# A change to a kernel

A Trainium2 kernel in Tile for eight cores. Each change is traced through the code before it is run; then its result is given, and at the end why.

## The inputs

From the reference program:

~~~python
D_MODEL = 1024
BATCH = 1
SEQ = 512
DEPTH = 1
CHUNK = 64
Q_BLOCK = 128
FOX_HEADS = 6
FOX_HEAD_DIM = 64
FOX_WIDTH = FOX_HEADS * FOX_HEAD_DIM
FOX_FORGET_BIAS_MEAN = 3.0
HGRN_HEADS = 4
HGRN_KEY_DIM = 128
HGRN_VAL_DIM = 96
HGRN_KEY_WIDTH = HGRN_HEADS * HGRN_KEY_DIM
HGRN_VAL_WIDTH = HGRN_HEADS * HGRN_VAL_DIM
CONV_CH = 256
CONV_WIDTH = 31
N_BRANCH = 3
BRANCH_WIDTH = FOX_WIDTH + HGRN_VAL_WIDTH + CONV_CH
D_FF = 2816
FFN_CONV_WIDTH = 3
EPS = 1e-6
IN_SIZES = (FOX_WIDTH, FOX_WIDTH, FOX_WIDTH, FOX_HEADS,
            HGRN_KEY_WIDTH, HGRN_KEY_WIDTH, HGRN_VAL_WIDTH, HGRN_VAL_WIDTH,
            CONV_CH, CONV_CH, N_BRANCH * D_MODEL)
IN_WIDTH = sum(IN_SIZES)
IN_SPLITS = tuple(int(v) for v in np.cumsum(IN_SIZES)[:-1])
kernel_name = "hybrid_fox_hgrn2_conformer_gated_trunk"
_first_inputs = setup_float32
_narrow_inputs = setup_float32
~~~

The reference program's inputs, by name, type and shape, before any split over the cores:

~~~text
x: bfloat16 [1, 512, 1024]
norm_mix_g: bfloat16 [1, 1024]
w_in: bfloat16 [1, 1024, 6534]
fox_forget_b: bfloat16 [1, 6]
fox_q_norm_g: bfloat16 [1, 64]
fox_k_norm_g: bfloat16 [1, 64]
hgrn_lb_logits: bfloat16 [1, 512]
hgrn_out_norm_g: bfloat16 [1, 96]
conv_dw_w: bfloat16 [1, 31, 256]
conv_dw_b: bfloat16 [1, 256]
conv_norm_g: bfloat16 [1, 256]
conv_norm_b: bfloat16 [1, 256]
gate_b: bfloat16 [1, 3072]
w_branch: bfloat16 [1, 1024, 1024]
w_out: bfloat16 [1, 1024, 1024]
norm_ffn_g: bfloat16 [1, 1024]
w_up: bfloat16 [1, 1024, 5632]
ffn_dw_w: bfloat16 [1, 3, 2816]
ffn_dw_b: bfloat16 [1, 2816]
w_down: bfloat16 [1, 2816, 1024]
~~~

## The kernel

This version passes the check below. Parts that the changes do not touch are left out, as marked.

~~~python
from contextlib import ExitStack
import numpy as np
import ml_dtypes
from concourse import mybir, bass
AF = mybir.ActivationFunctionType
ALU = mybir.AluOpType
AX = mybir.AxisListType
BF = mybir.dt.bfloat16
F32 = mybir.dt.float32
G = [list(range(8))]
EPS = 1e-6
PSUM = bass.MemoryType.PSUM
def input_shard_spec():
    return {}
def _consts():
    r = np.arange(128)
    u, t = r[:, None], r[None, :]
    ident = (u == t).astype(np.float32)
    dl, mk = [], []
    for h in (64, 32, 16, 8, 4, 2, 1):
        mid = (t // (2 * h)) * (2 * h) + h
        right = t >= mid
# ... lines 23 to 27 left out
    ones = np.ones((128, 128))
    neg = np.where(t > u, -1e30, 0.0)
    bd = np.tile(np.eye(32), (4, 1))
# ... lines 31 to 36 left out
def kernel(tc, ins, outs):
    nc = tc.nc
    out = outs[0]
    pid = nc.partition_id()
    half = pid % 2
# ... lines 42 to 51 left out
    V, S, T, P = nc.vector, nc.scalar, nc.tensor, nc.gpsimd
    def rsq(o, i, eps):
        S.activation(o, i, AF.Ln, bias=eps)
        S.activation(o, o, AF.Exp, scale=-0.5)
    def sig_log(o, x, e):
        S.activation(e, x, AF.Abs)
        S.activation(e, e, AF.Exp, scale=-1.0)
        S.activation(e, e, AF.Ln, bias=1.0)
        V.scalar_tensor_tensor(o, x, 0.0, e, ALU.min, ALU.subtract)
    def tt(o, a, b, op):
        return V.tensor_tensor(o, a, b, op)
    with tc.sbuf_pool(name="main", bufs=1) as sb:
        def tl(shape, dt, name, tag=None, bufs=1):
            return sb.tile(shape, dt, name=name, tag=tag or name, bufs=bufs)
        gsend = [tl([128, 8, 64], BF, f"gsend{n}") for n in range(3)]
        grecv = [tl([128, 8, 64], BF, f"grecv{n}") for n in range(3)]
        rrecv = tl([128, 8, 64], F32, "rrecv")
        csend, crecv = tl([32, 8, 64], BF, "csend"), tl([32, 8, 64], BF, "crecv")
        asend, arecv = tl([64, 8, 64], BF, "asend"), tl([64, 8, 64], BF, "arecv")
        bsend, brecv = tl([96, 8, 64], BF, "bsend"), tl([96, 8, 64], BF, "brecv")
        ssend, srecv = tl([128, 96], BF, "ssend"), tl([128, 8, 96], BF, "srecv")
        hsend = [tl([128, 2, 64], BF, f"hsend{i}") for i in range(4)]
# ... lines 74 to 79 left out
        SP = nc.sync
        E = mybir.EngineType
        stack = ExitStack()
        stack.enter_context(tc.manual_schedule(engines={E.PE, E.Activation, E.DVE, E.SP, E.Pool}))
        xsend = [tl([128, 2, 64], BF, f"xsend{i}") for i in range(4)]
        wz_h = tl([128, 8, 224], BF, "wz_h")
# ... lines 86 to 95 left out
        g8 = tl([8, 128], BF, "g8")
        gq, gk = tl([64, 1], BF, "gq"), tl([64, 1], BF, "gk")
        fb = tl([128, 1], BF, "fb")
        gho = tl([96, 1], BF, "gho")
        wrow = tl([40, 32], BF, "wrow")
        cb = tl([1, 4, 32], BF, "cb")
        gb = tl([128, 3], BF, "gb")
        lng, lnb = tl([128, 2], BF, "lng"), tl([128, 2], BF, "lnb")
        gffn = tl([128, 8], BF, "gffn")
        xm = tl([64, 1024], BF, "xm")
        wba, wbb, wbc = tl([128, 3, 1024], BF, "wba"), tl([96, 4, 1024], BF, "wbb"), tl([128, 2, 1024], BF, "wbc")
        wout = tl([128, 8, 1024], BF, "wout")
        wdn = tl([128, 3, 1024], BF, "wdn")
        MT = [(0, 128), (128, 128), (256, 96)]
        fw, fbb = tl([128, 3, 3], BF, "fw"), tl([128, 3], BF, "fbb")
        epst = tl([128, 1], F32, "epst")
        U = tl([128, 136], BF, "U")
        aug = tl([128, 4, 2, 66], BF, "aug")
        gcol = tl([66, 1], F32, "gcol")
        gbf = tl([128, 3], F32, "gbf")
        lgf, lbf = tl([128, 2], F32, "lgf"), tl([128, 2], F32, "lbf")
        zero = tl([128, 512], BF, "zero")
        id2 = tl([64, 64], BF, "id2")
        gate_scr = tl([1, 16], BF, "gate_scr")
        gate_n = [0]
        def load_after(t):
            n = gate_n[0]
            gate_n[0] += 1
            SP.dma_start(out=gate_scr[0:1, 2 * n:2 * n + 2], in_=t)
        S.dma_start(out=c_id[:], in_=d_a[:, 0:128])
        S.dma_start(out=g8[:], in_=ins["norm_mix_g"][0].rearrange("(k p) -> k p", p=128))
        SP.dma_start(out=xm[:], in_=x[bass.ds(pid * 64, 64), :])
        S.preload_act_table_set("natural_log_exp_and_others")
        def ldw(dst, off):
            SP.dma_start(out=dst, in_=w_in[:, :, bass.ds(off, dst.shape[2])])
        ldw(wz_h[:, :, 0:128], hb * 128 + 1670)
        for i in range(3):
            ldw(wz_a[:, :, i * 64:i * 64 + 64], ha * 64 + 384 * i)
        wb = ins["w_branch"][0]
        wo4 = ins["w_out"][0].rearrange("(k p) c -> p k c", p=128)
        def load_wout(i):
            SP.dma_start(out=wout[:, 2 * i:2 * i + 2, :], in_=wo4[:, 2 * i:2 * i + 2, :])
        gmf = tl([128, 8], F32, "gmf")
        V.memset(zero[:], 0.0)
        ident = c_id[:]
        dsuf = c_a[:, 0:128]
        ones = c_a[:, 128:256]
        negm = c_a[:, 256:384]
        bd = c_a[:, 384:416]
        dlev = c_a[:, 416:1440]
        V.memset(epst[:], EPS)
        V.memset(wrow[:], 0.0)
        V.memset(aug[:, :, 0, 64:66], 1.0)
# ... lines 149 to 153 left out
        ) as cc:
            sems = list(cc.sems)
            def send(dst, src, i, **kw):
                inc = cc.remote_dma_broadcast_einops(dst, src, remote_sem=sems[i], **kw)
                cc.wait_inc(sems[i], inc, acquire=[dst])
            A2A = "R p S f -> S p R f"
            with tc.tile_pool(name="psB", bufs=8, space=PSUM) as psm:
                def sm(dt=F32):
                    return psm.tile([128, 512 if dt == F32 else 1024], dt, tag="sm", name="sm")
                def warm(n, N=512):
                    w_ = sm()
                    for _ in range(n):
                        T.matmul(w_[:, 0:N], zero[:, 0:128], zero[:, 0:N], start=True, stop=True)
                def rows(k, r, n):
                    return hTp[k // 2][:, k % 2, r:r + n, :].rearrange("p R r -> p (R r)")
                def own(k, i, n=2):
                    return hTp[k // 2][:, k % 2, bass.ds(half * 4 + 2 * i, n), :].rearrange("p R r -> p (R r)")
                warm(4)
                pgm = sm(BF)
                T.transpose(pgm[:, 0:8], g8[:], ident[0:8, 0:8])
                warm(4)
                sqj = sb.tile([64, 1024], BF, name="sqj", tag="sqj", bufs=2)
                ssa, ssb = tl([64, 1], F32, "ssa"), tl([64, 1], F32, "ssb")
                S.activation(sqj[:, 0:512], xm[:, 0:512], AF.Square, scale=1.0 / 32.0, accum_out=ssa[:])
                V.tensor_tensor_reduce(sqj[:, 512:1024], xm[:, 512:1024], xm[:, 512:1024], 1.0 / 1024.0, EPS, ALU.mult, ALU.add, ssb[:])
                S.activation(ssa[:], ssa[:], AF.Ln, bias=ssb[:])
                S.activation(ssa[:], ssa[:], AF.Exp, scale=-0.5)
                S.copy(gmf[:], pgm[:, 0:8])
                xn = sb.tile([64, 1024], BF, name="xn", tag="xn", bufs=3)
                pt = [sm(BF), sm(BF)]
                for h in range(2):
                    V.tensor_scalar(xn[:, h * 512:(h + 1) * 512], xm[:, h * 512:(h + 1) * 512], ssa[:], None, ALU.mult)
                    for k in range(4):
                        T.transpose(pt[h][:, k * 64:(k + 1) * 64], xn[:, h * 512 + k * 128:h * 512 + (k + 1) * 128], ident[0:64, 0:64])
                for i in range(4):
                    tt(xsend[i][:], pt[i // 2][:, (i % 2) * 128:(i % 2 + 1) * 128].rearrange("p (k s) -> p k s", k=2),
                       gmf[:, 2 * i:2 * i + 2].unsqueeze(2).to_broadcast([128, 2, 64]), ALU.mult)
                    send(hTp[i][:], xsend[i][:], 21 + i, repeat="R p j r -> S p j R r")
                load_after(xsend[3][0:1, 0, 0:2])
                SP.dma_start(out=c_a[:], in_=d_a[:, 128:])
                ldw(wz_b[:, :, 0:1], ha + 1152)
                ldw(wz_b[:, :, 1:33], pid * 32 + 3206)
                ldw(wz_b[:, :, 33:65], pid * 32 + 2950)
                ldw(wz_q[:], hb * 128 + 1158)
                ldw(wz_h[:, :, 128:224], hb * 96 + 2182)
                ldw(wz_g[:], hb * 96 + 2566)
                SP.dma_start(out=c_f[:], in_=d_f[:, :])
                SP.dma_start(out=c_m[:], in_=d_m[:, :].rearrange("p (l t) -> p l t", l=8))
                ldw(wz_gl[:], pid * 384 + 3462)
                SP.dma_start(out=gho[:], in_=ins["hgrn_out_norm_g"][0:1, :].rearrange("a p -> p a"))
                SP.dma_start(out=gb[:], in_=ins["gate_b"][0, bass.ds(pid * 384, 384)].rearrange("(n c) -> c n", n=3))
                SP.dma_start(out=lng[:], in_=ins["conv_norm_g"][0].rearrange("(k p) -> p k", p=128))
                SP.dma_start(out=lnb[:], in_=ins["conv_norm_b"][0].rearrange("(k p) -> p k", p=128))
                SP.dma_start(out=gffn[:], in_=ins["norm_ffn_g"][0].rearrange("(k p) -> p k", p=128))
                SP.dma_start(out=wbc[:], in_=wb[768:1024, :].rearrange("(k p) c -> p k c", p=128))
                P.dma_start(out=fb[:], in_=ins["fox_forget_b"][0:1, bass.ds(ha, 1)].to_broadcast([128, 1]))
                P.dma_start(out=wrow[5:36, :], in_=ins["conv_dw_w"][0, :, bass.ds(pid * 32, 32)])
                P.dma_start(out=cb[:], in_=ins["conv_dw_b"][0:1, bass.ds(pid * 32, 32)].unsqueeze(1).to_broadcast([1, 4, 32]))
                P.dma_start(out=gq[:], in_=ins["fox_q_norm_g"][0:1, :].rearrange("a p -> p a"))
                P.dma_start(out=gk[:], in_=ins["fox_k_norm_g"][0:1, :].rearrange("a p -> p a"))
                P.memset(U[:], 0.0)
                P.memset(bsend[:], 0.0)
                P.dma_start(out=flag[:], in_=d_fl[bass.ds(pid, 1), :].rearrange("a p -> p a"))
                zs = tl([128, 4, 192], F32, "zs")
                zbs = tl([128, 4, 65], F32, "zbs")
# ... lines 219 to 224 left out
                def hf_mm(k):
                    for i in range(2):
                        T.matmul(hf[:, i, :], own(k, i), wz_h[:, k, 0:128], start=k == 0 and i == 0, stop=k == 7 and i == 1)
                def za_mm(k):
                    for t in range(4):
                        T.matmul(pz[t // 2][:, (t % 2) * 192:(t % 2 + 1) * 192], rows(k, 2 * t, 2), wz_a[:, k, :],
                                 start=k == 0 and t % 2 == 0, stop=k == 7 and t % 2 == 1)
# ... lines 232 to 240 left out
                S.activation(ex[:], hf, AF.Abs)
                S.activation(ex[:], ex[:], AF.Exp, scale=-1.0)
                S.activation(ex[:], ex[:], AF.Ln, bias=1.0)
                kT_h, qT_h = tl([128, 256], BF, "kT_h"), tl([128, 256], BF, "qT_h")
                lfb = tl([128, 2, 128], BF, "lfb")
# ... lines 246 to 250 left out
                HG = [tl([128, 31, 128], BF, f"HG{i}") for i in range(2)]
# ... lines 252 to 256 left out
                def h_exp(i):
                    pe = [sm(), sm()]
                    pes.append(pe)
                    for h in range(2):
                        T.matmul(pe[h][:], lfb[:, i, :], dlev[:, h * 512:(h + 1) * 512], start=True, stop=True)
                def h_exp_a(i):
                    for h in range(2):
                        S.activation(Eb[i][:, 4 * h:4 * h + 4, :], pes[i][h][:].rearrange("p (l t) -> p l t", l=4), AF.Exp)
                def h_ks(i, eng):
                    kb = kT_h[:, i * 128:(i + 1) * 128]
                    eng.tensor_tensor(ks[i], Eb[i][:, 0:7, :], kb.unsqueeze(1).to_broadcast([128, 7, 128]), ALU.mult)
                def h_qs(i, eng):
                    qb = qT_h[:, i * 128:(i + 1) * 128]
                    eng.tensor_tensor(qs[i], Eb[i], qb.unsqueeze(1).to_broadcast([128, 8, 128]), ALU.mult)
                def h_score(i):
                    qb = qT_h[:, i * 128:(i + 1) * 128]
                    kb = kT_h[:, i * 128:(i + 1) * 128]
                    pa = [sm(), sm()]
                    for l in range(8):
                        if l < 7:
                            T.matmul(pa[l // 4][:, (l % 4) * 128:(l % 4 + 1) * 128], ks[i][:, l, :], qs[i][:, l, :], start=True, stop=True)
                        else:
                            T.matmul(pa[l // 4][:, (l % 4) * 128:(l % 4 + 1) * 128], kb, qb, start=True, stop=True)
                    return pa
                def h_mask(i, pa, a=0, b=8):
                    tt(Am[i][:, a:b, :], pa[a // 4][:].rearrange("p (l t) -> p l t", l=4), c_m[:, a:b, :], ALU.mult)
                def sq_half(h):
                    S.activation(sqk[:, 2 * h:2 * h + 2, :], zs[:, 2 * h:2 * h + 2, 0:128], AF.Square, scale=0.125)
                def sq_red(h):
                    V.tensor_reduce(rqk[:, 4 * h:4 * h + 4], sqk[:, 2 * h:2 * h + 2, :].rearrange("p t (a d) -> p (t a) d", a=2), AX.X, ALU.add)
# ... lines 287 to 351 left out
                def hg_mm(a, b):
                    for k in range(a, b):
                        T.matmul(phg[0:96, 0:256], wz_g[:, k, :], own(k, 0, 4), start=k == 0, stop=k == 7)
# ... lines 355 to 363 left out
                hgl = tl([96, 256], F32, "hgl")
                S.activation(hge[:], hgz[:], AF.Abs)
                S.activation(hge[:], hge[:], AF.Exp, scale=-1.0)
                S.activation(hge[:], hge[:], AF.Ln, bias=1.0)
                kend = tl([128, 2, 128], BF, "kend")
                P.tensor_tensor(kend[:], kn[:], es[:], ALU.mult)
                V.tensor_scalar(aug[:, :, 1, 64], pc[:, 0:4], -1.0, None, ALU.mult)
                V.scalar_tensor_tensor(aug[:, :, 1, 65], pc[:, 0:4], -1.0, aug[:, :, 1, 64], ALU.mult, ALU.subtract)
                un = tl([128, 4, 32], BF, "un")
                tt(un[:], zbs[:, :, 33:65], sg[:], ALU.mult)
                V.scalar_tensor_tensor(gcol[0:64, :], gq[:], 0.125, gk[:], ALU.mult, ALU.mult)
                ptr = [sm(BF), sm(BF)]
                for a in range(2):
                    for t in range(4):
                        T.transpose(ptr[a][0:66, t * 128:(t + 1) * 128], aug[:, t, a, :], ident)
                qT, kT = tl([66, 512], BF, "qT"), tl([66, 512], BF, "kT")
                V.tensor_scalar(qT[:], ptr[0][0:66, 0:512], gcol[:], None, ALU.mult)
                S.copy(kT[:], ptr[1][0:66, 0:512])
                h_mask(0, pa0, 0, 4)
                pu = sm()
                for t in range(4):
                    for q in range(4):
                        T.matmul(pu[32 * q:32 * q + 32, t * 32:(t + 1) * 32], un[:, t, :], ident[:, q:128:4], start=True, stop=True)
                S.copy(U[:, 8:136], pu[:, 0:128])
                KV = tl([128, 96], F32, "KV")
                Sb = tl([128, 2, 96], BF, "Sb")
                pst = sm()
                for i in range(2):
                    T.matmul(pst[:, i * 96:(i + 1) * 96], kend[:, i, :], hib[:, i, :], start=True, stop=True)
                S.copy(KV[:], pst[:, 0:96])
                vb = tl([128, 4, 64], BF, "vb")
                P.tensor_copy(vb[:], zs[:, :, 128:192])
                V.scalar_tensor_tensor(ssend[:], KV[:], Eb[1][:, 7, 127:128], pst[:, 96:192], ALU.mult, ALU.add)
                send(srecv[:], ssend[:], 16, repeat="R p f -> S p R f")
                load_after(ssend[0:1, 0:2])
                SP.dma_start(out=wba[:], in_=wb[0:384, :].rearrange("(k p) c -> p k c", p=128))
                pgs = {}
                def gmm(n, a, b):
                    if a == 0:
                        pgs[n] = sm()
                    for k in range(a, b):
                        T.matmul(pgs[n][:, 0:512], wz_gl[:, k, n * 128:(n + 1) * 128], rows(k, 0, 8), start=k == 0, stop=k == 7)
                def gate_f(n, dve=False):
                    if dve:
                        V.tensor_scalar(gsend[n][:], pgs[n][:, 0:512].rearrange("p (s r) -> p s r", s=8), gbf[:, n:n + 1], None, ALU.add)
                        return
                    S.activation(gsend[n][:], pgs[n][:, 0:512].rearrange("p (s r) -> p s r", s=8), AF.Identity, bias=gb[:, n:n + 1])
                def gate_s(n):
                    send(grecv[n][:], gsend[n][:], (2, 17, 18)[n], rearrange=A2A)
                nm = [tl([128, 1], F32, f"nm{q}") for q in range(4)]
                rsum = [tl([128, 1], F32, f"rsum{q}") for q in range(4)]
                def at_s(qt):
                    N = (qt + 1) * 128
                    ps = sm()
                    T.matmul(ps[:, 0:N], qT[:, qt * 128:N], kT[:, 0:N], start=True, stop=False)
                    T.matmul(ps[:, qt * 128:N], ident, negm, start=False, stop=True)
                    V.tensor_reduce(nm[qt][:], ps[:, 0:N], AX.X, ALU.max, negate=True)
                    Pr = tl([128, 512], BF, f"Pr{qt}")
                    S.activation(Pr[:, 0:N], ps[:, 0:N], AF.Exp, bias=nm[qt][:], accum_out=rsum[qt][:])
                    return Pr
                def at_t(qt, Pr, eng):
                    N = (qt + 1) * 128
                    pp = sm(BF)
                    for j in range(qt + 1):
                        T.transpose(pp[:, j * 128:(j + 1) * 128], Pr[:, j * 128:(j + 1) * 128], ident)
                    PT = tl([128, 512], BF, f"PT{qt}")
                    (S.copy if eng is S else V.tensor_copy)(PT[:, 0:N], pp[:, 0:N])
                    V.reciprocal(rsum[qt][:], rsum[qt][:])
                    return PT
                def at_o(qt, PT):
                    po2 = sm()
                    for j in range(qt + 1):
                        T.matmul(po2[:, 0:64], PT[:, j * 128:(j + 1) * 128], vb[:, j, :], start=j == 0, stop=j == qt)
                    on = sb.tile([128, 64], BF, name="on", tag="on", bufs=2)
                    V.tensor_scalar(on[:], po2[:, 0:64], rsum[qt][:], None, ALU.mult)
                    return on
                def at_f(qt, on):
                    pot = sm(BF)
                    T.transpose(pot[0:64, 0:128], on[:], ident)
                    V.tensor_copy(asend[:, 2 * qt:2 * qt + 2, :], pot[0:64, 0:128].rearrange("p (s r) -> p s r", s=2))
                wup = ins["w_up"][0].rearrange("(k p) c -> p k c", p=128)
                gmm(0, 0, 1)
                Pr3 = at_s(3)
                Pr2 = at_s(2)
                Pr1 = at_s(1)
                Pr0 = at_s(0)
                h_qs(1, V)
                gmm(0, 1, 5)
                PT3 = at_t(3, Pr3, V)
                pcv = sm()
                for m in range(9):
                    T.matmul(pcv[:, 0:128], wdg[:, 4 * m:4 * m + 4, :].rearrange("p g c -> p (g c)"), U[:, m:m + 128], start=m == 0, stop=False)
                T.matmul(pcv[:, 0:128], cb[:].rearrange("a g c -> a (g c)"), ones[0:1, :], start=False, stop=True)
                h_mask(0, pa0, 4, 8)
                PT2 = at_t(2, Pr2, S)
                gmm(0, 5, 8)
                for g in range(4):
                    S.copy(csend[:].rearrange("c s (t g) -> c g s t", g=4)[:, 3 - g, :, :],
                           pcv[32 * g:32 * g + 32, 0:128].rearrange("p (s t) -> p s t", s=8))
                send(crecv[:], csend[:], 0, rearrange=A2A)
                load_after(csend[0:1, 0, 0:2])
                SP.dma_start(out=wbb[:], in_=wb[384:768, :].rearrange("(k p) c -> p k c", p=96))
                load_wout(0)
                P.tensor_scalar(id2[:], ident[0:64, 0:64], 2.0, None, ALU.mult)
                P.tensor_copy(lgf[:], lng[:])
                P.tensor_copy(lbf[:], lnb[:])
                gate_f(0)
                gate_s(0)
                pa1 = h_score(1)
                PT1 = at_t(1, Pr1, V)
                on3 = at_o(3, PT3)
                V.tensor_scalar(Sb[:, 0, :], srecv[:, prev, :].rearrange("p a f -> p (a f)"), flag[:], None, ALU.mult)
                V.scalar_tensor_tensor(Sb[:, 1, :], Sb[:, 0, :], Eb[0][:, 7, 127:128], KV[:], ALU.mult, ALU.add)
                PT0 = at_t(0, Pr0, S)
                h_mask(1, pa1, 0, 4)
                on2 = at_o(2, PT2)
                h_mask(1, pa1, 4, 8)
                po = sm()
                poi = po[0:96, 0:256]
                def hout(i):
                    o_ = po[0:96, i * 128:(i + 1) * 128]
                    for l in range(8):
                        T.matmul(o_, hib[:, i, :], Am[i][:, l, :], start=l == 0, stop=False)
                    T.matmul(o_, Sb[:, i, :], qs[i][:, 7, :], start=False, stop=True)
                hout(0)
                at_f(3, on3)
                on1 = at_o(1, PT1)
                at_f(2, on2)
                on0 = at_o(0, PT0)
                gmm(2, 0, 2)
                hout(1)
                at_f(1, on1)
                sqo = tl([96, 256], BF, "sqo")
                S.activation(sqo[:], poi, AF.Square, scale=float(96 ** -0.5))
                at_f(0, on0)
                send(arecv[:], asend[:], 1, rearrange=A2A)
                load_after(asend[0:1, 0, 0:2])
                load_wout(1)
                for m, (o, n) in enumerate(MT):
                    SP.dma_start(out=fw[0:n, m, :], in_=ins["ffn_dw_w"][0, :, bass.ds(pid * 352 + o, n)].rearrange("t c -> c t"))
                    SP.dma_start(out=fbb[0:n, m:m + 1], in_=ins["ffn_dw_b"][0:1, bass.ds(pid * 352 + o, n)].rearrange("a c -> c a"))
                gmm(2, 2, 3)
                pms = sm()
                T.matmul(pms[0:96, 0:256], ones[0:96, 0:96], sqo[:], start=True, stop=True)
                yc = tl([128, 2, 64], BF, "yc")
                for q in range(4):
                    V.tensor_copy(yc[32 * q:32 * q + 32, :, :], crecv[:, q:8:4, :])
                ycq = tl([128, 2, 64], BF, "ycq")
                tt(ycq[:], yc[:], yc[:], ALU.mult)
                rs = tl([96, 256], F32, "rs")
                S.activation(rs[:], pms[0:96, 0:256], AF.Ln, bias=epst[0:96, :])
                V.scalar_tensor_tensor(hgl[:], hgz[:], 0.0, hge[:], ALU.min, ALU.subtract)
                V.scalar_tensor_tensor(rs[:], rs[:], -0.5, hgl[:], ALU.mult, ALU.add)
                gmm(2, 3, 5)
                S.activation(rs[:], rs[:], AF.Exp)
                pl = sm()
                for i in range(2):
                    T.matmul(pl[:, 0:64], ones, yc[:, i, :], start=i == 0, stop=i == 1)
                for i in range(2):
                    T.matmul(pl[:, 64:128], ones, ycq[:, i, :], start=i == 0, stop=i == 1)
                gmm(2, 5, 8)
                hgs = tl([96, 256], F32, "hgs")
                V.scalar_tensor_tensor(hgs[:], hgz[:], gho[:], poi, ALU.mult, ALU.mult)
                tt(bsend[:, bass.ds(half * 4, 4), :], hgs[:].rearrange("p (s r) -> p s r", s=4),
                   rs[:].rearrange("p (s r) -> p s r", s=4), ALU.mult)
                send(brecv[:], bsend[:], 3, rearrange=A2A)
                mu = tl([128, 64], F32, "mu")
                V.tensor_scalar(mu[:], pl[:, 0:64], 1.0 / 256.0, None, ALU.mult)
                mu2 = tl([128, 64], F32, "mu2")
                tt(mu2[:], mu[:], mu[:], ALU.mult)
                var = tl([128, 64], F32, "var")
                V.scalar_tensor_tensor(var[:], pl[:, 64:128], 1.0 / 256.0, mu2[:], ALU.mult, ALU.subtract)
                V.tensor_scalar(var[:], var[:], 0.0, None, ALU.max)
                rsq(var[:], var[:], epst[:])
                yl = tl([128, 2, 64], F32, "yl")
                tt(yl[:], yc[:], mu[:].unsqueeze(1).to_broadcast([128, 2, 64]), ALU.subtract)
                gate_f(2)
                gate_s(2)
                load_after(gsend[2][0:1, 0, 0:2])
                load_wout(2)
                tt(yl[:], yl[:], var[:].unsqueeze(1).to_broadcast([128, 2, 64]), ALU.mult)
                for i in range(2):
                    V.tensor_scalar(yl[:, i, :], yl[:, i, :], lgf[:, i:i + 1], lbf[:, i:i + 1], ALU.mult, ALU.add)
                ye = tl([128, 2, 64], F32, "ye")
                ys = tl([128, 2, 64], F32, "ys")
                sig_log(ys[:], yl[:], ye[:])
                S.activation(ys[:], ys[:], AF.Exp)
                S.preload_act_table_set("silu_and_others")
                ycs = tl([128, 2, 64], BF, "ycs")
                tt(ycs[:], yl[:], ys[:], ALU.mult)
                gmm(1, 0, 8)
                ya = tl([128, 3, 64], BF, "ya")
                V.tensor_copy(ya[0:64, :, :], arecv[:, 0:6:2, :])
                V.tensor_copy(ya[64:128, :, :], arecv[:, 1:6:2, :])
                bsel = tl([96, 4, 64], BF, "bsel")
                tt(bsel[:], brecv[:, 0:8:2, :], brecv[:, 1:8:2, :], ALU.add)
                V.tensor_copy(gbf[:], gb[:])
                gate_f(1, True)
                gate_s(1)
                load_after(gsend[1][0:1, 0, 0:2])
                wug = tl([128, 8, 352], BF, "wug", "HG0")
                wuv = tl([128, 8, 352], BF, "wuv", "HG1")
                load_wout(3)
                SP.dma_start(out=wug[:], in_=wup[:, :, bass.ds(pid * 352, 352)])
                def v8(ap):
                    return ap.rearrange("p (j r) -> p j r", j=8)
                gt = tl([128, 8, 3, 64], BF, "gt")
                gtf = gt[:].rearrange("p R i r -> p (R i) r")
                for n in range(3):
                    S.activation(gt[:, :, n, :], grecv[n][:], AF.Tanh, scale=0.5)
                S.preload_act_table_set("natural_log_exp_and_others")
                pA, pC, pB = sm(), sm(), sm()
                for j in range(8):
                    for i in range(3):
                        T.matmul(pA[:, j * 64:(j + 1) * 64], wba[:, i, j * 128:(j + 1) * 128], ya[:, i, :], start=i == 0, stop=i == 2)
                pX = [sm(), sm()]
                for j in range(8):
# ... lines 581 to 591 left out
                def gmul(o, n, pp, i):
                    j0 = (i - 8 * n) % 3
                    V.scalar_tensor_tensor(o[:, j0:8:3, :], gtf[:, 8 * n + j0:8 * n + 8:3, :], 1.0, v8(pp[:, 0:512])[:, j0:8:3, :], ALU.add, ALU.mult)
                for i in range(2):
                    gmul(m2, 0, pA, i)
# ... lines 597 to 599 left out
                gmul(m1, 2, pC, 2)
                tt(m1[:], m1[:], m2[:], ALU.add)
                for i in range(2):
                    gmul(m3, 1, pB, i)
                gmul(m3, 1, pB, 2)
                for h in range(2):
                    hs = slice(4 * h, 4 * h + 4)
                    tt(mg[:, hs, :], m1[:, hs, :], m3[:, hs, :], ALU.add)
                warm(3)
                pS = sm()
                x2b = tl([128, 8, 64], BF, "x2b")
                sq2 = tl([128, 8, 64], BF, "sq2")
                def v4(ap):
                    return ap.rearrange("p (j r) -> p j r", j=4)
# ... lines 614 to 618 left out
                for h in range(4):
                    V.scalar_tensor_tensor(hsend[h][:], v4(pX[h // 2][:, 0:256])[:, 2 * (h % 2):2 * (h % 2) + 2, :], 0.5,
                                           gffn[:, 2 * h:2 * h + 2].unsqueeze(2).to_broadcast([128, 2, 64]), ALU.mult, ALU.mult)
                    send(hrecv[h][:], hsend[h][:], 4 + h, repeat="R p j r -> S p R j r")
                for h in range(2):
                    hs = slice(4 * h, 4 * h + 4)
                    S.activation(sq2[:, hs, :], v4(pX[h][:, 0:256]), AF.Square, scale=1.0 / 64.0)
                    for j in range(4 * h, 4 * h + 4):
                        T.matmul(pS[:, 0:64], ones, sq2[:, j, :], start=j == 0, stop=j == 7)
                r2 = tl([128, 64], F32, "r2")
                rsq(r2[:], pS[:, 0:64], epst[:])
                send(rrecv[:], r2[:], 19, repeat="R p r -> S p R r")
                S.preload_act_table_set("silu_and_others")
                for h in range(2):
                    V.tensor_scalar(x2b[:, 4 * h:4 * h + 4, :], v4(pX[h][:, 0:256]), 0.5, None, ALU.mult)
                send(x2r[:], x2b[:], 20, rearrange="R p S r -> S p R r")
                load_after(x2b[0:1, 0, 0:2])
                SP.dma_start(out=wuv[:], in_=wup[:, :, bass.ds(pid * 352 + 2816, 352)])
                SP.dma_start(out=wdn[:, 0:2, :], in_=ins["w_down"][0, bass.ds(pid * 352, 256), :].rearrange("(k p) c -> p k c", p=128))
                SP.dma_start(out=wdn[0:96, 2, :], in_=ins["w_down"][0, bass.ds(pid * 352 + 256, 96), :])
                fwf = tl([128, 3, 3], F32, "fwf")
                for m, (o, n) in enumerate(MT):
                    P.tensor_copy(fwf[0:n, m, :], fw[0:n, m, :])
                dsend = [tl([128, 8, 128], BF, f"dsend{i}", f"hTp{i}") for i in range(4)]
                pgt = [sm() for _ in range(3)]
                pvt = [sm() for _ in range(3)]
                hid = tl([128, 3, 512], BF, "hid", "wz_h")
                def up(p_, w, m, ks_):
                    o, n = MT[m]
                    for k in ks_:
                        T.matmul(p_[0:n, :], w[:, k, o:o + n], hrecv[k // 2][:, :, k % 2, :], start=k == 0, stop=k == 7)
# ... lines 650 to 653 left out
                s1ra = tl([128, 3, 512], F32, "s1ra", "wz_gl")
                gss = [tl([128, 512], F32, f"gs{m}", ("sqj", "sqj", "wz_q")[m], (2, 2, 1)[m]) for m in range(3)]
                def conv_g(m):
                    o, n = MT[m]
                    c1 = tl([128, 512], F32, f"c1{m}", "xn", 3)
                    tt(gss[m][0:n, :], pgt[m][0:n, :], rr[0:n, :], ALU.mult)
                    S.activation(c1[0:n, :], gss[m][0:n, :], AF.Identity, scale=fwf[0:n, m, 2:3], bias=fbb[0:n, m:m + 1])
                    c1s.append(c1)
                def conv_b(m):
                    o, n = MT[m]
                    g_, c1 = gss[m], c1s[m]
                    V.scalar_tensor_tensor(c1[0:n, 1:], g_[0:n, 0:511], fw[0:n, m, 1:2], c1[0:n, 1:], ALU.mult, ALU.add)
                    V.scalar_tensor_tensor(c1[0:n, 2:], g_[0:n, 0:510], fw[0:n, m, 0:1], c1[0:n, 2:], ALU.mult, ALU.add)
                    s1 = sb.tile([128, 512], BF, name="s1", tag="s1", bufs=2)
                    S.activation(s1[0:n, :], c1[0:n, :], AF.Silu)
                    s1r = s1ra[:, m, :]
                    P.tensor_tensor(s1r[0:n, :], s1[0:n, :], rr[0:n, :], ALU.mult)
                    s1s.append(s1r)
                for m in range(3):
# ... lines 673 to 676 left out
                conv_b(2)
                for m, (o, n) in enumerate(MT):
                    up(pvt[m], wuv, m, range(0, 8))
                    tt(hid[0:n, m, :], pvt[m][0:n, :], s1s[m][0:n, :], ALU.mult)
                def down(t):
                    pd = [sm(), sm()]
                    for ms in ((0, 1), (2,)):
                        for c in range(2):
                            for m in ms:
                                n = MT[m][1]
                                T.matmul(pd[c][:], hid[0:n, m, t * 128:(t + 1) * 128], wdn[0:n, m, c * 512:(c + 1) * 512], start=m == 0, stop=m == 2)
                    for c in range(2):
                        (V.tensor_copy if c else S.copy)(dsend[t][:, 4 * c:4 * c + 4, :], pd[c][:].rearrange("p (s f) -> p s f", s=4))
                    send(drecv[t][:], dsend[t][:], 8 + t, rearrange=A2A)
                def owner(t):
                    pf = sm()
                    o_ = pf[:, 0:128]
                    T.matmul(o_, x2r[:, 2 * t:2 * t + 2, :].rearrange("p R r -> p (R r)"), ident, start=True, stop=False)
                    for r in range(8):
                        T.matmul(o_, ident, drecv[t][:, r, :], start=False, stop=r == 7)
                    V.tensor_copy(osend[t][:], o_)
                    send(orecv[t][:], osend[t][:], 12 + t, repeat="R p f -> S p R f")
                    SP.dma_start(out=out[0][t * 128:(t + 1) * 128, :].rearrange("p (R f) -> p R f", R=8), in_=orecv[t][:])
                down(0)
                down(1)
# ... lines 702 to 712 left out
~~~

## The check

Each version is built for the chip and then run in the instruction-level simulator with its race detector on. The run must end, and the outputs must be finite and agree with the reference within bounds. A version can fail by a data race, a semaphore race, a deadlock, NaN or inf, wrong values, a read of memory that it has not written, or a refusal by the build. The simulator fills memory that was never written with NaN and refuses most reads of bytes that still belong to an earlier tile. Tile gives a tile its slot at its first write; tiles of one tag take their slots in the order in which the code first writes them, while other ready work may be reordered; a deadlock over slots is found when the kernel is built. The race detector takes semaphore waits and drains, with what follows from them, as order. Queue order serves between TensorE's matmuls and transposes, except in the row-tile case below; on another engine it does not order a compute instruction's write after an earlier compute instruction's read, whatever the distance. It also counts as data races, when nothing orders them, two engines on one PSUM bank and 32-partition quadrant, reads included; two matmuls from different row tiles of one tiling mode into one bank and quadrant; and two Pool instructions in which different Q7 cores both read or both write the same 16 partitions, the cores being counted from each operand's start partition. A wait on an engine's compute instruction covers its earlier compute instructions. Most reads of SBUF or PSUM bytes last written under another tensor's name are refused, padding included.

## Change 1, to the kernel above

~~~diff
--- before.py
+++ after.py
@@ -99,21 +99,20 @@
         gho = tl([96, 1], BF, "gho")
         wrow = tl([40, 32], BF, "wrow")
         cb = tl([1, 4, 32], BF, "cb")
-        gb = tl([128, 3], BF, "gb")
-        lng, lnb = tl([128, 2], BF, "lng"), tl([128, 2], BF, "lnb")
-        gffn = tl([128, 8], BF, "gffn")
+        vrow = tl([15, 128], BF, "vrow")
+        vcol = tl([128, 15], F32, "vcol")
+        gffn, lgf, lbf, gbf = vcol[:, 0:8], vcol[:, 8:10], vcol[:, 10:12], vcol[:, 12:15]
         xm = tl([64, 1024], BF, "xm")
         wba, wbb, wbc = tl([128, 3, 1024], BF, "wba"), tl([96, 4, 1024], BF, "wbb"), tl([128, 2, 1024], BF, "wbc")
         wout = tl([128, 8, 1024], BF, "wout")
         wdn = tl([128, 3, 1024], BF, "wdn")
         MT = [(0, 128), (128, 128), (256, 96)]
-        fw, fbb = tl([128, 3, 3], BF, "fw"), tl([128, 3], BF, "fbb")
+        frow = tl([4, 352], BF, "frow")
+        fcol = tl([128, 3, 4], F32, "fcol")
         epst = tl([128, 1], F32, "epst")
         U = tl([128, 136], BF, "U")
         aug = tl([128, 4, 2, 66], BF, "aug")
         gcol = tl([66, 1], F32, "gcol")
-        gbf = tl([128, 3], F32, "gbf")
-        lgf, lbf = tl([128, 2], F32, "lgf"), tl([128, 2], F32, "lbf")
         zero = tl([128, 512], BF, "zero")
         id2 = tl([64, 64], BF, "id2")
         gate_scr = tl([1, 16], BF, "gate_scr")
@@ -201,11 +200,12 @@
                 SP.dma_start(out=c_m[:], in_=d_m[:, :].rearrange("p (l t) -> p l t", l=8))
                 ldw(wz_gl[:], pid * 384 + 3462)
                 SP.dma_start(out=gho[:], in_=ins["hgrn_out_norm_g"][0:1, :].rearrange("a p -> p a"))
-                SP.dma_start(out=gb[:], in_=ins["gate_b"][0, bass.ds(pid * 384, 384)].rearrange("(n c) -> c n", n=3))
-                SP.dma_start(out=lng[:], in_=ins["conv_norm_g"][0].rearrange("(k p) -> p k", p=128))
-                SP.dma_start(out=lnb[:], in_=ins["conv_norm_b"][0].rearrange("(k p) -> p k", p=128))
-                SP.dma_start(out=gffn[:], in_=ins["norm_ffn_g"][0].rearrange("(k p) -> p k", p=128))
+                SP.dma_start(out=vrow[0:8, :], in_=ins["norm_ffn_g"][0].rearrange("(k p) -> k p", p=128))
+                SP.dma_start(out=vrow[8:10, :], in_=ins["conv_norm_g"][0].rearrange("(k p) -> k p", p=128))
+                SP.dma_start(out=vrow[10:12, :], in_=ins["conv_norm_b"][0].rearrange("(k p) -> k p", p=128))
+                SP.dma_start(out=vrow[12:15, :], in_=ins["gate_b"][0, bass.ds(pid * 384, 384)].rearrange("(n c) -> n c", n=3))
                 SP.dma_start(out=wbc[:], in_=wb[768:1024, :].rearrange("(k p) c -> p k c", p=128))
+                SP.dma_start(out=wba[:, 0:1, :], in_=wb[0:128, :].rearrange("(k p) c -> p k c", p=128))
                 P.dma_start(out=fb[:], in_=ins["fox_forget_b"][0:1, bass.ds(ha, 1)].to_broadcast([128, 1]))
                 P.dma_start(out=wrow[5:36, :], in_=ins["conv_dw_w"][0, :, bass.ds(pid * 32, 32)])
                 P.dma_start(out=cb[:], in_=ins["conv_dw_b"][0:1, bass.ds(pid * 32, 32)].unsqueeze(1).to_broadcast([1, 4, 32]))
@@ -396,7 +396,7 @@
                 V.scalar_tensor_tensor(ssend[:], KV[:], Eb[1][:, 7, 127:128], pst[:, 96:192], ALU.mult, ALU.add)
                 send(srecv[:], ssend[:], 16, repeat="R p f -> S p R f")
                 load_after(ssend[0:1, 0:2])
-                SP.dma_start(out=wba[:], in_=wb[0:384, :].rearrange("(k p) c -> p k c", p=128))
+                SP.dma_start(out=wba[:, 1:3, :], in_=wb[128:384, :].rearrange("(k p) c -> p k c", p=128))
                 pgs = {}
                 def gmm(n, a, b):
                     if a == 0:
@@ -407,7 +407,7 @@
                     if dve:
                         V.tensor_scalar(gsend[n][:], pgs[n][:, 0:512].rearrange("p (s r) -> p s r", s=8), gbf[:, n:n + 1], None, ALU.add)
                         return
-                    S.activation(gsend[n][:], pgs[n][:, 0:512].rearrange("p (s r) -> p s r", s=8), AF.Identity, bias=gb[:, n:n + 1])
+                    S.activation(gsend[n][:], pgs[n][:, 0:512].rearrange("p (s r) -> p s r", s=8), AF.Identity, bias=gbf[:, n:n + 1])
                 def gate_s(n):
                     send(grecv[n][:], gsend[n][:], (2, 17, 18)[n], rearrange=A2A)
                 nm = [tl([128, 1], F32, f"nm{q}") for q in range(4)]
@@ -447,7 +447,10 @@
                 Pr2 = at_s(2)
                 Pr1 = at_s(1)
                 Pr0 = at_s(0)
+                pv = sm(BF)
+                T.transpose(pv[:, 0:15], vrow[:], ident[0:15, 0:15])
                 h_qs(1, V)
+                V.tensor_copy(vcol[:], pv[:, 0:15])
                 gmm(0, 1, 5)
                 PT3 = at_t(3, Pr3, V)
                 pcv = sm()
@@ -465,18 +468,17 @@
                 SP.dma_start(out=wbb[:], in_=wb[384:768, :].rearrange("(k p) c -> p k c", p=96))
                 load_wout(0)
                 P.tensor_scalar(id2[:], ident[0:64, 0:64], 2.0, None, ALU.mult)
-                P.tensor_copy(lgf[:], lng[:])
-                P.tensor_copy(lbf[:], lnb[:])
                 gate_f(0)
                 gate_s(0)
                 pa1 = h_score(1)
                 PT1 = at_t(1, Pr1, V)
                 on3 = at_o(3, PT3)
+                on2 = at_o(2, PT2)
                 V.tensor_scalar(Sb[:, 0, :], srecv[:, prev, :].rearrange("p a f -> p (a f)"), flag[:], None, ALU.mult)
+                h_mask(1, pa1, 0, 4)
+                PT0 = at_t(0, Pr0, S)
+                on1 = at_o(1, PT1)
                 V.scalar_tensor_tensor(Sb[:, 1, :], Sb[:, 0, :], Eb[0][:, 7, 127:128], KV[:], ALU.mult, ALU.add)
-                PT0 = at_t(0, Pr0, S)
-                h_mask(1, pa1, 0, 4)
-                on2 = at_o(2, PT2)
                 h_mask(1, pa1, 4, 8)
                 po = sm()
                 poi = po[0:96, 0:256]
@@ -486,47 +488,30 @@
                         T.matmul(o_, hib[:, i, :], Am[i][:, l, :], start=l == 0, stop=False)
                     T.matmul(o_, Sb[:, i, :], qs[i][:, 7, :], start=False, stop=True)
                 hout(0)
-                at_f(3, on3)
-                on1 = at_o(1, PT1)
-                at_f(2, on2)
-                on0 = at_o(0, PT0)
-                gmm(2, 0, 2)
-                hout(1)
-                at_f(1, on1)
-                sqo = tl([96, 256], BF, "sqo")
-                S.activation(sqo[:], poi, AF.Square, scale=float(96 ** -0.5))
-                at_f(0, on0)
-                send(arecv[:], asend[:], 1, rearrange=A2A)
-                load_after(asend[0:1, 0, 0:2])
-                load_wout(1)
-                for m, (o, n) in enumerate(MT):
-                    SP.dma_start(out=fw[0:n, m, :], in_=ins["ffn_dw_w"][0, :, bass.ds(pid * 352 + o, n)].rearrange("t c -> c t"))
-                    SP.dma_start(out=fbb[0:n, m:m + 1], in_=ins["ffn_dw_b"][0:1, bass.ds(pid * 352 + o, n)].rearrange("a c -> c a"))
-                gmm(2, 2, 3)
-                pms = sm()
-                T.matmul(pms[0:96, 0:256], ones[0:96, 0:96], sqo[:], start=True, stop=True)
                 yc = tl([128, 2, 64], BF, "yc")
                 for q in range(4):
                     V.tensor_copy(yc[32 * q:32 * q + 32, :, :], crecv[:, q:8:4, :])
                 ycq = tl([128, 2, 64], BF, "ycq")
                 tt(ycq[:], yc[:], yc[:], ALU.mult)
-                rs = tl([96, 256], F32, "rs")
-                S.activation(rs[:], pms[0:96, 0:256], AF.Ln, bias=epst[0:96, :])
-                V.scalar_tensor_tensor(hgl[:], hgz[:], 0.0, hge[:], ALU.min, ALU.subtract)
-                V.scalar_tensor_tensor(rs[:], rs[:], -0.5, hgl[:], ALU.mult, ALU.add)
-                gmm(2, 3, 5)
-                S.activation(rs[:], rs[:], AF.Exp)
+                at_f(3, on3)
+                at_f(2, on2)
+                on0 = at_o(0, PT0)
+                hout(1)
+                sqo = tl([96, 256], BF, "sqo")
+                S.activation(sqo[:], poi, AF.Square, scale=float(96 ** -0.5))
                 pl = sm()
                 for i in range(2):
                     T.matmul(pl[:, 0:64], ones, yc[:, i, :], start=i == 0, stop=i == 1)
                 for i in range(2):
                     T.matmul(pl[:, 64:128], ones, ycq[:, i, :], start=i == 0, stop=i == 1)
-                gmm(2, 5, 8)
-                hgs = tl([96, 256], F32, "hgs")
-                V.scalar_tensor_tensor(hgs[:], hgz[:], gho[:], poi, ALU.mult, ALU.mult)
-                tt(bsend[:, bass.ds(half * 4, 4), :], hgs[:].rearrange("p (s r) -> p s r", s=4),
-                   rs[:].rearrange("p (s r) -> p s r", s=4), ALU.mult)
-                send(brecv[:], bsend[:], 3, rearrange=A2A)
+                at_f(1, on1)
+                at_f(0, on0)
+                send(arecv[:], asend[:], 1, rearrange=A2A)
+                load_after(asend[0:1, 0, 0:2])
+                load_wout(1)
+                gmm(2, 0, 2)
+                pms = sm()
+                T.matmul(pms[0:96, 0:256], ones[0:96, 0:96], sqo[:], start=True, stop=True)
                 mu = tl([128, 64], F32, "mu")
                 V.tensor_scalar(mu[:], pl[:, 0:64], 1.0 / 256.0, None, ALU.mult)
                 mu2 = tl([128, 64], F32, "mu2")
@@ -534,19 +519,29 @@
                 var = tl([128, 64], F32, "var")
                 V.scalar_tensor_tensor(var[:], pl[:, 64:128], 1.0 / 256.0, mu2[:], ALU.mult, ALU.subtract)
                 V.tensor_scalar(var[:], var[:], 0.0, None, ALU.max)
-                rsq(var[:], var[:], epst[:])
+                S.activation(var[:], var[:], AF.Ln, bias=epst[:])
+                rs = tl([96, 256], F32, "rs")
+                S.activation(rs[:], pms[0:96, 0:256], AF.Ln, bias=epst[0:96, :])
+                S.activation(var[:], var[:], AF.Exp, scale=-0.5)
                 yl = tl([128, 2, 64], F32, "yl")
                 tt(yl[:], yc[:], mu[:].unsqueeze(1).to_broadcast([128, 2, 64]), ALU.subtract)
-                gate_f(2)
-                gate_s(2)
-                load_after(gsend[2][0:1, 0, 0:2])
-                load_wout(2)
+                V.scalar_tensor_tensor(hgl[:], hgz[:], 0.0, hge[:], ALU.min, ALU.subtract)
+                V.scalar_tensor_tensor(rs[:], rs[:], -0.5, hgl[:], ALU.mult, ALU.add)
+                gmm(2, 2, 8)
+                S.activation(rs[:], rs[:], AF.Exp)
+                hgs = tl([96, 256], F32, "hgs")
+                V.scalar_tensor_tensor(hgs[:], hgz[:], gho[:], poi, ALU.mult, ALU.mult)
+                tt(bsend[:, bass.ds(half * 4, 4), :], hgs[:].rearrange("p (s r) -> p s r", s=4),
+                   rs[:].rearrange("p (s r) -> p s r", s=4), ALU.mult)
+                send(brecv[:], bsend[:], 3, rearrange=A2A)
                 tt(yl[:], yl[:], var[:].unsqueeze(1).to_broadcast([128, 2, 64]), ALU.mult)
                 for i in range(2):
                     V.tensor_scalar(yl[:, i, :], yl[:, i, :], lgf[:, i:i + 1], lbf[:, i:i + 1], ALU.mult, ALU.add)
                 ye = tl([128, 2, 64], F32, "ye")
                 ys = tl([128, 2, 64], F32, "ys")
                 sig_log(ys[:], yl[:], ye[:])
+                gate_f(2)
+                gate_s(2)
                 S.activation(ys[:], ys[:], AF.Exp)
                 S.preload_act_table_set("silu_and_others")
                 ycs = tl([128, 2, 64], BF, "ycs")
@@ -555,15 +550,17 @@
                 ya = tl([128, 3, 64], BF, "ya")
                 V.tensor_copy(ya[0:64, :, :], arecv[:, 0:6:2, :])
                 V.tensor_copy(ya[64:128, :, :], arecv[:, 1:6:2, :])
+                gate_f(1, True)
+                gate_s(1)
                 bsel = tl([96, 4, 64], BF, "bsel")
                 tt(bsel[:], brecv[:, 0:8:2, :], brecv[:, 1:8:2, :], ALU.add)
-                V.tensor_copy(gbf[:], gb[:])
-                gate_f(1, True)
-                gate_s(1)
                 load_after(gsend[1][0:1, 0, 0:2])
                 wug = tl([128, 8, 352], BF, "wug", "HG0")
                 wuv = tl([128, 8, 352], BF, "wuv", "HG1")
+                load_wout(2)
                 load_wout(3)
+                SP.dma_start(out=frow[0:3, :], in_=ins["ffn_dw_w"][0, :, bass.ds(pid * 352, 352)])
+                SP.dma_start(out=frow[3:4, :], in_=ins["ffn_dw_b"][0:1, bass.ds(pid * 352, 352)])
                 SP.dma_start(out=wug[:], in_=wup[:, :, bass.ds(pid * 352, 352)])
                 def v8(ap):
                     return ap.rearrange("p (j r) -> p j r", j=8)
@@ -636,9 +633,10 @@
                 SP.dma_start(out=wuv[:], in_=wup[:, :, bass.ds(pid * 352 + 2816, 352)])
                 SP.dma_start(out=wdn[:, 0:2, :], in_=ins["w_down"][0, bass.ds(pid * 352, 256), :].rearrange("(k p) c -> p k c", p=128))
                 SP.dma_start(out=wdn[0:96, 2, :], in_=ins["w_down"][0, bass.ds(pid * 352 + 256, 96), :])
-                fwf = tl([128, 3, 3], F32, "fwf")
+                pfw = sm(BF)
                 for m, (o, n) in enumerate(MT):
-                    P.tensor_copy(fwf[0:n, m, :], fw[0:n, m, :])
+                    T.transpose(pfw[0:n, 4 * m:4 * m + 4], frow[:, o:o + n], ident[0:4, 0:4])
+                V.tensor_copy(fcol[:], pfw[:, 0:12].rearrange("p (m t) -> p m t", m=3))
                 dsend = [tl([128, 8, 128], BF, f"dsend{i}", f"hTp{i}") for i in range(4)]
                 pgt = [sm() for _ in range(3)]
                 pvt = [sm() for _ in range(3)]
@@ -657,13 +655,13 @@
                     o, n = MT[m]
                     c1 = tl([128, 512], F32, f"c1{m}", "xn", 3)
                     tt(gss[m][0:n, :], pgt[m][0:n, :], rr[0:n, :], ALU.mult)
-                    S.activation(c1[0:n, :], gss[m][0:n, :], AF.Identity, scale=fwf[0:n, m, 2:3], bias=fbb[0:n, m:m + 1])
+                    S.activation(c1[0:n, :], gss[m][0:n, :], AF.Identity, scale=fcol[0:n, m, 2:3], bias=fcol[0:n, m, 3:4])
                     c1s.append(c1)
                 def conv_b(m):
                     o, n = MT[m]
                     g_, c1 = gss[m], c1s[m]
-                    V.scalar_tensor_tensor(c1[0:n, 1:], g_[0:n, 0:511], fw[0:n, m, 1:2], c1[0:n, 1:], ALU.mult, ALU.add)
-                    V.scalar_tensor_tensor(c1[0:n, 2:], g_[0:n, 0:510], fw[0:n, m, 0:1], c1[0:n, 2:], ALU.mult, ALU.add)
+                    V.scalar_tensor_tensor(c1[0:n, 1:], g_[0:n, 0:511], fcol[0:n, m, 1:2], c1[0:n, 1:], ALU.mult, ALU.add)
+                    V.scalar_tensor_tensor(c1[0:n, 2:], g_[0:n, 0:510], fcol[0:n, m, 0:1], c1[0:n, 2:], ALU.mult, ALU.add)
                     s1 = sb.tile([128, 512], BF, name="s1", tag="s1", bufs=2)
                     S.activation(s1[0:n, :], c1[0:n, :], AF.Silu)
                     s1r = s1ra[:, m, :]
~~~

### Trace

1. The hunks, in order.
 - Tiles: `gb`, `lng`, `lnb`, `gffn`, `fw`, `fbb`, `gbf`, `lgf`, `lbf` go. `vrow` [15,128] BF, `vcol` [128,15] F32, `frow` [4,352] BF and `fcol` [128,3,4] F32 come; `gffn`, `lgf`, `lbf`, `gbf` become slices of `vcol`.
 - Loads: four row-wise DMAs fill `vrow`; `wba[:, 0:1, :]` is loaded early.
 - The late load becomes `wba[:, 1:3, :]`.
 - `gate_f` takes its bias from `gbf`.
 - `pv = sm(BF)`: a transpose, then a Vector copy to `vcol`.
 - The Pool copies to `lgf`/`lbf` go; `on2`, `on1` and the masks are reordered.
 - The `yc`, `ycq`, `pl` work moves up; `at_f`, the gmm(2) pieces and `pms` move; the `fw`/`fbb` DMAs go.
 - `rsq(var)` is split; `gate_f(2)` moves down, and its `load_after` goes.
 - `gate_f(1, True)` moves before `bsel`; `load_wout(2)` and the `frow` DMAs land before `wug`.
 - `fwf` is replaced by `pfw = sm(BF)`, three transposes and a copy to `fcol`.
 - `conv_g` and `conv_b` read `fcol`.

2. `vrow` coverage. The DMAs write rows 0:8, 8:10, 10:12 and 12:15, all 128 columns: 8+2+2+3 = 15 rows, each once. The sources are 1024 = 8·128, 256 = 2·128 twice, and 384 = 3·128. The reader is `T.transpose(pv[:, 0:15], vrow[:], ident[0:15, 0:15])`: in [15,128], out [128,15]. Slices 0:8, 8:10, 10:12, 12:15 of `vcol` match the row blocks in order.

3. Does an odd count of 15 spoil anything? The Trainium skill's PSUM page says a 2-byte transpose writes pairs, and a last slot without a partner is paired with zero. So column 15 of `pv` becomes zero. `V.tensor_copy(vcol[:], pv[:, 0:15])` reads 0..14 only, on all 128 partitions, and all of those are outputs of the transpose. The run is unit-step from offset 0, so each element is in place. Input and output are both BF.

4. Readers of `vcol`. The copy stands after `h_qs(1, V)`. `gate_f(0)` with `gbf[:, 0:1]`, `gate_f(2)`, `gate_f(1, True)`, the `lgf`/`lbf` scaling and `gffn` in `hsend` all come later in the code. The operands are F32 [P,1] scalars, or a [128,2] slice broadcast in a tensor operand. The values pass bf16 to fp32 unchanged. Among the printed lines no use of `gb`, `lng`, `lnb`, `fw`, `fbb` or `fwf` is left.

5. Slots of tag "sm" (8) in the attention part. At `pv` the tiles whose last reader is still ahead are `pa0[1]` and `pgs[0]`; each `ps` has its last reader, the S Exp, before `pv`. That is 2 long-lived tiles plus `pv`. After `gate_f(0)` frees `pgs[0]`: `pa1` holds 2, the `pp` of PT1 and the `po2` of on3 and on2 are read at once, and `h_mask(1, pa1, 0, 4)` frees one. `pp` of PT0, `po2` of on1, mask 4:8, then `po` follow. From `po` on, the long-lived ones are `po`, `pl`, `pgs[2]`, `pms`: 4, with `pot` tiles passing through. Could a first write wait on a later reader? That needs eight tiles whose readers are ahead; the maximum is about five.

6. Accumulation groups. `hout(0)` and `hout(1)` still write disjoint columns of `po` one after the other, and gmm(2) is split as 0:2 and 2:8 with start at k=0 and stop at k=7. `pl` closes columns 0:64 before the start=True on 64:128. No group reopens after another has cleared its bits.

7. Does the earlier read of `crecv` close a cycle across cores? `V.tensor_copy(yc[32 * q:32 * q + 32, :, :], crecv[:, q:8:4, :])` needs every core's `csend`, sent before `gate_f(0)`. That send depends on `pcv`, whose matmuls precede it, and on nothing that Vector does after `yc`. The send order arecv, brecv, grecv[2], grecv[1] is the same on both sides of the diff, with semaphores 1, 3, 18, 17 each used once. No cycle.

8. Normalisation chain. `var` Ln, `rs` Ln, then `var` Exp with scale -0.5: the same formula as `rsq`. `pms` is written before the `rs` Ln, `sqo` before `pms`, and `yl` subtract before the multiply by `var`. `ye` and `ys` keep their order. `hgs` reads `poi` after both `hout` calls. `asend` is filled by `at_f` for 3, 2, 1, 0 before its send.

9. Gated DMAs. `load_after(gsend[2]...)` disappears, so the printed gates fall from seven to six; `gate_scr` has room for eight. The removed gate guarded only the timing of `load_wout(2)`, whose destination `wout[:, 4:6, :]` has no other writer. `wba` block 0 early and blocks 1:3 late cover all three blocks.

10. `frow`: rows 0:3 are the three taps, row 3 the bias, 352 columns each, all written. The transposes, with MT = (0,128), (128,128), (256,96):
 - m=0: `frow[:, 0:128]` to `pfw[0:128, 0:4]`.
 - m=1: `frow[:, 128:256]` to `pfw[0:128, 4:8]`.
 - m=2: `frow[:, 256:352]` to `pfw[0:96, 8:12]`.
 Each has four columns at an 8-byte multiple, K=4 from partition 0, so pairing and row tile are in order.

11. Who writes partitions 96..127 of columns 8..11? The next line is `V.tensor_copy(fcol[:], pfw[:, 0:12].rearrange("p (m t) -> p m t", m=3))`. It reads 128 partitions × 12 columns. `pfw[0:n, ...]` with n=96 stops at partition 95, so 32 × 4 elements, bytes 16..23 of the bank on quadrant 3, are never written under `pfw`.

12. Might another writer cover them? No memset of `pfw` exists. By the Trainium skill's PSUM page, clearing bits over a zero region leaves data in place, and a write does not touch the inactive partitions; here n=96 is three whole quadrants, so the fourth is not even in the region. `pfw` is a rotating slot: the pool of 8 has been through dozens of tiles, such as the `warm` outputs of 128 × 512 fp32, so those bytes last belonged to some earlier "sm" tile. The check refuses such a read even where the values are not used; that `conv_g` later takes only `fcol[0:n, ...]` does not help, since the copy itself does the reading.

13. The remaining place: the `pfw`, `pgt` and `pvt` slots. `pfw` is released by the copy right after it; 1+3+3 is at most seven, and `pX` and `pS` have their readers earlier. No deadlock. `conv_b` scalars `fcol[0:n, m, 1:2]` and `[0:1]` match taps 1 and 0, and bias 3:4 matches row 3.

14. Weighing. Steps 2 to 10 and 13 close with no fault in build, order or slots. Steps 11 and 12 give a read on every schedule of PSUM bytes that `pfw` never wrote: partitions 96..127, columns 8..11. The bytes hold another tile's data rather than fresh NaN, so the expected first failure is a refused read at the `fcol` copy, well before an output could go wrong.

Verdict before the run: it reads memory that it has not written, or goes out of bounds (chance of passing: 4 in 100).

### Result

The version read memory that it had not written, or went out of bounds.

~~~text
concourse.bass_interp.WorkerFailure: Worker process crashed during simulation: 1 (exit code 1), 2 (exit code 1), 3 (exit code 1), 4 (exit code 1), 5 (exit code 1), 6 (exit code 1), 7 (exit code 1), 8 (exit code 1)
Worker 1 raised RuntimeError: Attempt to read data for psum tensor sm_1027 (id: 61) accessed memory that's potentially conflicting with
- sm_789 (line 161, id: 53)
(The other workers' errors are in this exception's `raised`, and on stderr.)
~~~

## Trying a fix

Steps 11 and 12 found it. `sm_1027` (id 61) is likely `pfw`, and `sm_789` (id 53) the earlier tile owning partitions 96..127, columns 8..11. Each copy must stop at its block's `n` partitions, as every `fcol` reader does.

~~~diff
--- before.py
+++ after.py
@@ -637,5 +637,6 @@
                 for m, (o, n) in enumerate(MT):
                     T.transpose(pfw[0:n, 4 * m:4 * m + 4], frow[:, o:o + n], ident[0:4, 0:4])
-                V.tensor_copy(fcol[:], pfw[:, 0:12].rearrange("p (m t) -> p m t", m=3))
+                for m, (o, n) in enumerate(MT):
+                    V.tensor_copy(fcol[0:n, m, :], pfw[0:n, 4 * m:4 * m + 4])
                 dsend = [tl([128, 8, 128], BF, f"dsend{i}", f"hTp{i}") for i in range(4)]
                 pgt = [sm() for _ in range(3)]
~~~

The three copies read 128, 128 and 96 partitions, four columns each, exactly what the three transposes wrote. `fcol[96:128, 2, :]` stays unwritten, but `conv_g` and `conv_b` read only `fcol[0:n, m, ...]`. No tile or slot is added and `pfw` still ends before `pgt`. The remaining risk is a fault that the crash hid in the later convolution or in left-out lines; the printed readers show none, so passing is likely. Chance of passing: 90 in 100.

The patched version passed the check.

The run confirms that the unwritten part of `pfw` was the refused read and that no second fault lay behind it in the simulator; the patched version was not run on a chip. The patch removes that read, since each copy now reads exactly what one transpose wrote. It gives up the single copy to `fcol`: three Vector instructions stand in its place, and the rest of the change is kept.

## Why change 1 failed

The rule is the check's own: most reads of bytes last written under another tensor's name are refused, this Vector copy's among them, whether or not the values are used later. Before the change the taps came through `fw[0:n, m, :]` and `fwf[0:n, m, :]`, block by block, so the short block of 96 was never read past its end, and no PSUM slot was involved.

On a chip the stale values would land in `fcol[96:128, 2, :]`. For m = 2 `conv_g` and `conv_b` take `fcol[0:n, ...]` with n = 96, so nothing printed uses them: only the checker objects (not run on a chip).

The trace in hindsight. Steps 11 and 12 decided it. Step 5's count of "about five" is an estimate from the printed lines; the patched version, which keeps the change's order of tiles there, shows that no slot deadlock arises. That version also settles the other closed doubts for the simulator: the odd transpose of 15 columns, the earlier `crecv` read and the moved gates.

To carry over. When separate loads or transposes with a short last block are merged into one copy out of a tile, in PSUM or SBUF, compare the partitions written under that tile's name per column range with those that the copy reads, even if later code ignores the excess.
